# A change to a kernel

A Trainium2 kernel in raw Bass. Each change is traced through the code before it is run; then its result is given, and at the end why.

## The inputs

From the reference program:

~~~python
D_MODEL = 4096
BATCH = 1
SEQ = 256
DEPTH = 1
HGRN_HEADS = 16
HGRN_KEY_DIM = 128
HGRN_VAL_DIM = 128
HGRN_KEY_WIDTH = HGRN_HEADS * HGRN_KEY_DIM
HGRN_VAL_WIDTH = HGRN_HEADS * HGRN_VAL_DIM
CHUNK = 64
CONV_WIDTH = 2048
CONV_GROUPS = 16
CONV_K = 3
SPLIT_SIZES = (
    HGRN_KEY_WIDTH,
    HGRN_KEY_WIDTH,
    HGRN_VAL_WIDTH,
    HGRN_VAL_WIDTH,
    CONV_WIDTH,
    CONV_WIDTH,
    CONV_WIDTH,
    CONV_WIDTH,
    D_MODEL,
    D_MODEL,
)
IN_COLS = sum(SPLIT_SIZES)
EPS = 1e-6
kernel_name = "hgrn2_shortconv_gated_hybrid"
_drawn_inputs = setup_inputs
def setup_inputs(seed: int = 0) -> dict:
    key = jax.random.key(seed)
    ks = jax.random.split(key, 12)
    f32 = jnp.float32
    x = jax.random.normal(ks[0], (BATCH, SEQ, D_MODEL), f32)
    norm_w = 1.0 + 0.02 * jax.random.normal(ks[1], (DEPTH, D_MODEL), f32)
    w_in = jax.random.normal(ks[2], (DEPTH, D_MODEL, IN_COLS), f32) * D_MODEL ** -0.5
    lb_logits = 0.5 * jax.random.normal(ks[3], (DEPTH + 1, HGRN_KEY_WIDTH), f32)
    hgrn_norm_w = 1.0 + 0.02 * jax.random.normal(ks[4], (DEPTH, HGRN_VAL_DIM), f32)
    conv_w = jax.random.normal(ks[5], (DEPTH, CONV_K, CONV_WIDTH), f32) * CONV_K ** -0.5
    w_branch_a = jax.random.normal(ks[6], (DEPTH, HGRN_VAL_WIDTH, D_MODEL), f32) * HGRN_VAL_WIDTH ** -0.5
    w_branch_b = jax.random.normal(ks[7], (DEPTH, CONV_WIDTH, D_MODEL), f32) * CONV_WIDTH ** -0.5
    gate_bias = 0.01 * jax.random.normal(ks[8], (DEPTH, 2, D_MODEL), f32)
    w_out = jax.random.normal(ks[9], (DEPTH, D_MODEL, D_MODEL), f32) * D_MODEL ** -0.5
    final_norm_w = 1.0 + 0.02 * jax.random.normal(ks[10], (D_MODEL,), f32)
    return {"x": x, "norm_w": norm_w, "w_in": w_in, "lb_logits": lb_logits,
            "hgrn_norm_w": hgrn_norm_w, "conv_w": conv_w, "w_branch_a": w_branch_a,
            "w_branch_b": w_branch_b, "gate_bias": gate_bias, "w_out": w_out,
            "final_norm_w": final_norm_w}
def setup_inputs(seed=0):
    import zlib
    import numpy as np
    out = dict(_drawn_inputs(seed))
    spreads = {}
    factors = {'norm_w': 3.142, 'hgrn_norm_w': 64.0, 'gate_bias': 25.331, 'final_norm_w': 8.137}
    for name, (base, spread) in spreads.items():
        noise = np.random.default_rng([zlib.crc32(name.encode()), seed]).standard_normal(out[name].shape)
        drawn = base * np.exp(spread * noise) if base else spread * noise
        out[name] = __import__('jax').numpy.asarray(drawn.astype(out[name].dtype))
    for name, factor in factors.items():
        out[name] = (out[name] * factor).astype(out[name].dtype)
    return out
~~~

## The kernel

This version passes the check below. Parts that the changes do not touch are left out, as marked.

~~~python
import concourse.bass as bass
from concourse import mybir
from contextlib import ExitStack
F32 = mybir.dt.float32
F32R = mybir.dt.float32r
U32 = mybir.dt.uint32
ALU = mybir.AluOpType
ACT = mybir.ActivationFunctionType
AX = mybir.AxisListType
P = 128
T = 256
D = 4096
KT = D // P
BW = 2048
KB = BW // P
GW = 256
KC = 4
RING = 4
CD, CB = KT // KC, KB // KC
NP = BW // GW
NG = D // GW
XW = KC * P
XC = 1024
EARLY = 2
SLOTS = 16
LEVELS = (1, 2, 4, 8, 16, 32, 64, 128)
EPS = 1e-6
A_Q, A_F, A_I, A_G, C_B, C_C, C_H, C_G = (BW * n for n in range(8))
G_A, G_B = 8 * BW, 8 * BW + D
HGRN_GROUPS = (A_F, A_Q, A_I, A_G)
CONV_GROUPS = (C_G, C_C, C_H, C_B)
X_AHEAD = ((4, 5), (6,), (7,), ())
TURNS_BRANCH = 4 * CD // RING
TURNS_MERGE = (2 * CD + 2 * CB) // RING
TURNS_OUT = 2 * CD // RING
CONV_TURN = NP * TURNS_BRANCH
MERGE_TURN = 2 * CONV_TURN
OUT_TURN = MERGE_TURN + NG * TURNS_MERGE
CONV_GROUP = 4 * NP
MERGE_GROUP = 2 * CONV_GROUP
OUT_GROUP = MERGE_GROUP + 4 * NG
def build(nc, x, norm_w, w_in, lb_logits, hgrn_norm_w, conv_w, w_branch_a, w_branch_b,
          gate_bias, w_out, final_norm_w, out):
    ctx = ExitStack()
    with ctx:
        def sb(name, shape, dt=F32):
            return ctx.enter_context(nc.sbuf_tensor(name, shape, dt))
        def at(name, shape, offset, dt=F32):
            return nc.alloc_sbuf_tensor_at(name, shape, dt, offset=offset)
        def sem(name):
            return ctx.enter_context(nc.semaphore(name))
        base = (nc.sbuf_base + 31) // 32 * 32
        region_u = base
        region_y = region_u + KT * 2 * T * 4
        region_m = region_y + 2 * KB * 2 * T * 4
        region_end = region_m + KT * T * 4
        ctx.enter_context(nc.sbuf_tensor("arena", [P, (region_end - nc.sbuf_base + 3) // 4], F32))
        U = at("U", [P, KT, 2 * T], region_u, F32R)
        Y = at("Y", [P, 2 * KB, 2 * T], region_y, F32R)
        XS = at("XS", [P, 2, D], region_y)
        H = at("H", [P, 2, D], region_y)
        XR = at("XR", [P, 2, D], region_y + 2 * D * 4)
        MRG = at("MRG", [P, KT, T], region_m)
        FW = at("FW", [P, D], region_m)
        SQA = at("SQA", [P, XW], region_m)
        SQD = at("SQD", [P, XW], region_m + 4 * XW)
        VEC1 = at("VEC1", [P, P], region_m + 8 * XW)
        VEC2 = at("VEC2", [P, P], region_m + 8 * XW + 4 * P)
        ONES = at("ONES", [P, P], region_m + 8 * XW + 8 * P)
        W2 = 2 * T
        names = ["F", "V", "G", "SF", "SG", "PRE", "K", "SUF"]
        F, V, G, SF, SG, PRE, K, SUF = [at(n, [P, W2], region_m + 4 * W2 * i)
                                        for i, n in enumerate(names)]
        QX = at("QX", [P, 4, 192], region_m + 4 * W2 * len(names))
        QC = at("QC", [P, W2], region_m + 4 * W2 * len(names))
        scr = region_m + 4 * W2 * len(names) + 16 * 192
        KL = at("KL", [P, 2, W2], scr)
        UP = at("UP", [P, 2, T + 2], scr)
        QR = at("QR", [P, 2, T], scr + 16 * T)
        AD = at("AD", [P, 4, P], scr + 24 * T)
        AO = at("AO", [P, 2, P], scr + 32 * T)
        O = at("O", [P, W2], scr + 36 * T)
        O2 = at("O2", [P, W2], scr + 44 * T)
        RAW = [sb(f"RAW{i}", [P, KC, GW]) for i in range(RING)]
        WS = [sb(f"WS{i}", [P, KC, 2 * GW], F32R) for i in range(RING)]
        SM = [sb(f"SM{i}", [P, 2, T]) for i in range(2)]
        GA, GB, Z = [sb(n, [P, W2]) for n in ("GA", "GB", "Z")]
        MASK = sb("MASK", [P, 6 * 64])
        IDN = sb("IDN", [P, P])
        RB = sb("RB", [P, T])
        VT1 = sb("VT1", [P, P])
        VT2 = sb("VT2", [P, 49])
        LB = sb("LB", [P, 16])
        OMLB = sb("OMLB", [P, 16])
        LT = sb("LT", [P, 48])
        SSQ = sb("SSQ", [P, 2, NG])
        ST = sb("ST", [P, 20])
        RS = sb("RS", [P, 5, 4])
        EPT = sb("EPT", [P, 1])
        NW, HW0 = VT1[:, 0:KT], VT2[:, 48:49]
        PS = [ctx.enter_context(nc.psum_tensor(f"PS{i}", [P, 2, 512], F32)) for i in range(2)]
        SC = [ctx.enter_context(nc.psum_tensor(f"SC{i}", [P, 512], F32)) for i in range(2)]
        OB = ctx.enter_context(nc.psum_tensor("OB", [P, 512], F32))
        SS = ctx.enter_context(nc.psum_tensor("SS", [P, 512], F32))
        XB = [b[:, 0:T] for b in (PS[1][:, 0, :], PS[1][:, 1, :], SC[0], SC[1], OB, SS)]
        EPS_WRITTEN, IDN_WRITTEN, N_CONSTS = 1, 3, 19
        raw_loaded = [sem(f"raw_loaded{i}") for i in range(RING)]
        hi_ready = sem("hi_ready")
        lo_ready = sem("lo_ready")
        w_used = sem("w_used")
        small_out = sem("small_out")
        drained = sem("drained")
        x_loaded = [sem(f"x_loaded{i}") for i in range(CD)]
        vec_loaded = sem("vec_loaded")
        consts = sem("consts")
        x_sq = sem("x_sq")
        x_var = sem("x_var")
        x_std = sem("x_std")
        x_rstd = sem("x_rstd")
        x_spread = sem("x_spread")
        vec_turned = sem("vec_turned")
        vec_out = sem("vec_out")
        lb_shift = sem("lb_shift")
        lb_exp = sem("lb_exp")
        lb_ready = sem("lb_ready")
        x_turned = sem("x_turned")
        u_hi = sem("u_hi")
        u_ready = sem("u_ready")
# ... lines 129 to 138 left out
        merge_gate = sem("merge_gate")
# ... lines 140 to 150 left out
        stored = sem("stored")
        OUT_PIECES = [(0, 0, out_dve, 1), (1, 0, out_dve, 2), (0, 1, out_act, 1), (1, 1, out_dve, 3),
                      (0, 2, out_dve, 4), (1, 2, out_act, 2), (0, 3, out_dve, 5), (1, 3, out_act, 3)]
        block = ctx.enter_context(nc.Block())
        @block.sync
        def _(sp):
            def load_x(j):
                cols = slice(j * XW, (j + 1) * XW)
                sp.dma_start(XS[:, :, cols], x[0, :, cols].rearrange("(b p) c -> p b c", p=P)).then_inc(x_loaded[j], 16)
            def load(w, rows, col, turn, s, free=True):
                src = w[rows * KC * P:(rows + 1) * KC * P, bass.ds(col, GW)]
                if free:
                    sp.wait_ge(lo_ready, RING * turn + s - (RING - 1))
                sp.dma_start(RAW[s][:, :, :], src.rearrange("(k p) c -> p k c", p=P)).then_inc(raw_loaded[s], 16)
            def column(i, col):
                return i * GW + col if col else (i + 1) * GW - GW
            def branch(i, cols, turn0, first=False):
                for n, col in enumerate(cols):
                    col = column(i, col)
                    for c in range(CD):
                        if first and n == 0:
                            for j in ((c,) if c < RING else X_AHEAD[c - RING]):
                                load_x(j)
                        load(w_in[0], c, col, turn0 + TURNS_BRANCH * i + (n * CD + c) // RING, c % RING,
                             free=not (first and n == 0 and c < RING))
            branch(0, HGRN_GROUPS, 0, first=True)
            with sp.Fori(1, NP) as i:
                branch(i, HGRN_GROUPS, 0)
            with sp.Fori(0, NP) as i:
                branch(i, CONV_GROUPS, CONV_TURN)
            with sp.Fori(0, NG) as i:
                turn = MERGE_TURN + TURNS_MERGE * i
                for n, col in enumerate((G_A, G_B)):
                    col = column(i, col)
                    for c in range(CD):
                        load(w_in[0], c, col, turn + (n * CD + c) // RING, c % RING)
                col = column(i, 0)
                for n, w in enumerate((w_branch_a, w_branch_b)):
                    for c in range(CB):
                        load(w[0], c, col, turn + (2 * CD + n * CB + c) // RING, c % RING)
            with sp.Fori(0, NG // 2) as i:
                for n in range(2):
                    col = column(i * 2 + n, 0)
                    for c in range(CD):
                        load(w_out[0], c, col, OUT_TURN + TURNS_OUT * i + (n * CD + c) // RING, c % RING)
                    if n == 0:
                        sp.wait_ge(w_used, RING * OUT_TURN)
                        sp.wait_ge(m_ready, CD)
                    cols = bass.ds(col, GW)
                    sp.dma_start(XR[:, :, cols], x[0, :, cols].rearrange("(b p) c -> p b c", p=P)).then_inc(xr_loaded[n], 16)
                    sp.dma_start(FW[:, cols], final_norm_w[cols].partition_broadcast(P)).then_inc(xr_loaded[n], 16)
            for half, c, done, count in OUT_PIECES:
                sp.wait_ge(done, count)
                cols = slice(c * XC, (c + 1) * XC)
                sp.dma_start(out[0, half * P:(half + 1) * P, cols], H[:, half, cols]).then_inc(stored, 16)
            sp.wait_ge(stored, 16 * len(OUT_PIECES))
        @block.gpsimd
        def _(pool):
            pool.memset(EPT[:, :], EPS).then_inc(consts, 1)
            pool.memset(IDN[:, :], 0.0).then_inc(consts, 1)
            pool.wait_ge(consts, 2)
            pool.affine_select(out=IDN[:, :], in_=IDN[:, :], compare_op=ALU.not_equal, fill=1.0, base=0,
                               pattern=[[-1, P]], channel_multiplier=1).then_inc(consts, 1)
            pool.memset(MASK[:, :], 1.0).then_inc(consts, 1)
            pool.memset(ONES[:, :], 1.0).then_inc(consts, 1)
            pool.memset(AD[:, :, :], 0.0).then_inc(consts, 1)
            pool.memset(KL[:, :, :], 0.0).then_inc(consts, 1)
            pool.wait_ge(consts, 7)
            for n, m in enumerate(LEVELS[:6]):
                v = MASK[:, n * 64:(n + 1) * 64].rearrange("p (j r) -> p j r", r=m)
                pool.affine_select(out=v, in_=v, compare_op=ALU.is_ge, fill=0.0, base=0,
                                   pattern=[[-2 * m, 64 // m], [0, m]], channel_multiplier=1).then_inc(consts, 1)
                pool.wait_ge(consts, 8 + 2 * n)
                pool.affine_select(out=v, in_=v, compare_op=ALU.is_ge, fill=0.0, base=m - 1,
                                   pattern=[[2 * m, 64 // m], [0, m]], channel_multiplier=-1).then_inc(consts, 1)
        @block.scalar
        def _(act):
            act.dma_start(VEC1[0:32, :], norm_w.rearrange("a (k p) -> (a k) p", p=P)).then_inc(vec_loaded, 16)
            act.dma_start(VEC1[32:64, :], lb_logits.rearrange("a (k p) -> (a k) p", p=P)).then_inc(vec_loaded, 16)
            act.dma_start(VEC1[64:128, :], gate_bias.rearrange("a b (k p) -> (a b k) p", p=P)).then_inc(vec_loaded, 16)
            act.dma_start(VEC2[0:48, :], conv_w.rearrange("a b (k p) -> (a b k) p", p=P)).then_inc(vec_loaded, 16)
            act.dma_start(VEC2[48:49, :], hgrn_norm_w).then_inc(vec_loaded, 16)
            act.wait_ge(consts, EPS_WRITTEN)
            act.activation(ST[:, 19:20], EPT[:, :], ACT.Sqrt)
            def hi(turn, s, free=True):
                act.wait_ge(raw_loaded[s], turn * 16 + 16)
                if free:
                    act.wait_ge(w_used, RING * turn + s - (RING - 1))
                act.activation(WS[s][:, :, 0:GW], RAW[s][:, :, :], ACT.Copy).then_inc(hi_ready, 1)
            def small_half(group, chunks, par, free=True, positions=False):
                act.wait_ge(w_used, chunks)
                if free:
                    act.wait_ge(drained, group - 1)
                if positions:
                    for b in range(2):
                        op = act.activation(SM[par][:, b, :], PS[par][:, b, T:2 * T], ACT.Copy, scale=ST[:, 12 + b:13 + b])
                    op.then_inc(small_out, 1)
                else:
                    act.activation(SM[par][:, :, :], PS[par][:, :, T:2 * T], ACT.Copy).then_inc(small_out, 1)
            act.wait_ge(vec_out, 1)
            for c in range(CD):
                for k in range(KC * c, KC * (c + 1)):
                    act.wait_ge(x_turned, k + 1)
                    act.activation(U[:, k, 0:T], XB[k % len(XB)], ACT.Copy, scale=NW[:, k:k + 1]).then_inc(u_hi, 1)
                hi(c // RING, c % RING, free=c >= RING)
                act.wait_ge(x_loaded[c], 16)
                act.drain()
                act.activation(SQA[:, :], XS[:, 0, c * XW:(c + 1) * XW], ACT.Square,
                               accum_out=SSQ[:, 0, c:c + 1]).then_inc(x_sq, 1)
            act.wait_ge(x_var, 1)
            act.activation(ST[:, 10:12], ST[:, 8:10], ACT.Sqrt, bias=EPT[:, :], scale=1.0 / D).then_inc(x_std, 1)
            act.wait_ge(lb_shift, 1)
            act.activation(LT[:, 0:32], LT[:, 0:32], ACT.Exp).then_inc(lb_exp, 1)
            def attention(a, slot):
                if slot == 1:
                    act.wait_ge(drained, 4 * a + 4)
                    act.activation(SG[:, :], G[:, :], ACT.Sigmoid).then_inc(gate_g, 1)
                if slot == 11:
                    act.wait_ge(o_done, a + 1)
                    for g in range(4):
                        act.activation(O2[:, g * P:(g + 1) * P], OB[:, g * P:(g + 1) * P], ACT.Square,
                                       accum_out=RS[:, 4, g:g + 1])
                    act.drain()
                    act.activation(RS[:, 0, :], RS[:, 4, :], ACT.Sqrt, bias=EPT[:, :],
                                   scale=1.0 / P).then_inc(std_ready, 1)
            def gates(i):
                for h in range(2):
                    one = bass.ds(i * 2 + h, 1)
                    act.activation(PRE[:, h * T:(h + 1) * T], SF[:, h * T:(h + 1) * T], ACT.Identity,
                                   scale=OMLB[:, one], bias=LB[:, one])
                act.drain()
                act.activation(K[:, :], PRE[:, :], ACT.Copy, scale=-1.0, bias=1.0).then_inc(gate_f, 1)
            def branch(i, turn0, group0, a=None, first=False, is_conv=False):
                for slot in range(SLOTS):
                    for c in (2 * slot, 2 * slot + 1):
                        if not (first and slot < EARLY):
                            hi(turn0 + TURNS_BRANCH * i + c // RING + 1, c % RING)
                    if a is not None:
                        attention(a, slot)
                    if slot == 5:
                        act.wait_ge(drained, group0 + 4 * i + 1)
                        op = act.activation(SF[:, :], F[:, :], ACT.Sigmoid)
                        if is_conv:
                            op.then_inc(gate_f, 1)
                    if slot == 14 and not is_conv:
                        act.drain()
                        if a is None:
                            act.wait_ge(lb_ready, 1)
                        else:
                            act.wait_ge(level_ready, 8 * a + 8)
                        gates(i)
                    if slot % 4 == 3:
                        n = slot // 4
                        small_half(group0 + 4 * i + n, RING * (turn0 + TURNS_BRANCH * i) + CD * (n + 1), n % 2, free=not (first and n < 2), positions=n == 2 and not is_conv)
            branch(0, 0, 0, first=True)
            with act.Fori(1, NP) as i:
# ... lines 307 to 310 left out
            def merge(i, last=False):
# ... lines 312 to 314 left out
                for c in range(2 * CD + 2 * CB):
                    hi(turn + c // RING, c % RING)
                    if c in (CD + 2, 2 * CD + 2):
                        n = c // CD - 1
                        act.wait_ge(drained, group + n + 1)
                        for t in range(2):
                            gate = (GA, GB)[n][:, t * T:(t + 1) * T]
                            act.activation(gate, gate, ACT.Sigmoid,
                                           bias=VT1[:, bass.ds(i * 2 + (64 + n * KT + t), 1)]).then_inc(merge_gate, 1)
                    if c == CD - 1:
                        small_half(group, chunks + c + 1, 0)
                    if c == 2 * CD - 1:
                        small_half(group + 1, chunks + c + 1, 1)
                    if last and c > 2 * CD:
                        split_merged(c - 2 * CD - 1)
                    if c == 2 * CD + CB - 1:
# ... lines 331 to 333 left out
            def split_merged(n):
                act.wait_ge(w_used, RING * OUT_TURN - 2 * CB)
                act.wait_ge(merged, 2 * n + 2)
                act.activation(U[:, KC * n:KC * (n + 1), 0:T], MRG[:, KC * n:KC * (n + 1), :], ACT.Copy).then_inc(m_hi, 1)
# ... lines 338 to 341 left out
            def output(i, last=False):
                for n in range(2):
                    for c in range(CD if not (last and n == 1) else RING):
                        hi(OUT_TURN + TURNS_OUT * i + (n * CD + c) // RING + 1, c % RING)
                    if last and n == 1:
                        act.activation(ST[:, 19:20], EPT[:, :], ACT.Sqrt)
                    small_half(OUT_GROUP + 2 * i + n, RING * (OUT_TURN + TURNS_OUT * i) + CD * (n + 1), n)
                    act.wait_ge(h_ready, 2 * i + n + 1)
                    for b in range(2):
                        act.activation(SM[n][:, b, :], (GA, GB)[n][:, b * T:(b + 1) * T], ACT.Square,
                                       accum_out=SSQ[:, b, bass.ds(i * 2 + n, 1)]).then_inc(h_sq, 1)
            with act.Fori(0, NG // 2 - 1) as i:
                output(i)
            output(NG // 2 - 1, last=True)
            act.wait_ge(tail_var, 1)
            act.activation(ST[:, 10:12], ST[:, 8:10], ACT.Sqrt, bias=EPT[:, :], scale=1.0 / D).then_inc(tail_std, 1)
            act.wait_ge(tail_rstd, 1)
            for half, c, done, _ in OUT_PIECES:
                if done is out_act:
                    piece = H[:, half, c * XC:(c + 1) * XC]
                    act.activation(piece, piece, ACT.Copy, scale=ST[:, 12 + half:13 + half]).then_inc(out_act, 1)
        @block.vector
        def _(dve):
            channels, positions = "1/rms in the free axis", "1/rms on the partitions"
            def after():
                dve.drain()
            def rstd(r, std, var, tmp):
                dve.reciprocal(r, std)
                after()
                dve.tensor_tensor(tmp, r, r, ALU.mult)
                after()
                dve.tensor_tensor(tmp, tmp, var, ALU.mult)
                after()
                dve.tensor_scalar(tmp, tmp, -0.5, 1.5, ALU.mult, ALU.add)
                after()
                return dve.tensor_tensor(r, r, tmp, ALU.mult)
            dve.wait_ge(vec_turned, 1)
            dve.tensor_copy(VT1[:, :], SC[0][:, 0:P])
            dve.tensor_copy(VT2[:, :], SC[0][:, P:P + 49]).then_inc(vec_out, 1)
            after()
            def lo(turn, s):
                dve.wait_ge(hi_ready, RING * turn + s + 1)
                dve.tensor_tensor(WS[s][:, :, GW:2 * GW], RAW[s][:, :, :], WS[s][:, :, 0:GW],
                                  ALU.subtract).then_inc(lo_ready, 1)
            for c in range(CD):
                for k in range(KC * c, KC * (c + 1)):
                    dve.wait_ge(u_hi, k + 1)
                    dve.scalar_tensor_tensor(U[:, k, T:2 * T], XB[k % len(XB)], NW[:, k:k + 1], U[:, k, 0:T],
                                             ALU.mult, ALU.subtract).then_inc(u_ready, 1)
                lo(c // RING, c % RING)
                piece = XS[:, 1, c * XW:(c + 1) * XW]
                dve.wait_ge(x_loaded[c], 16)
                dve.tensor_tensor_reduce(out=SQD[:, :], in0=piece, in1=piece, scale=1.0, scalar=0.0,
                                         op0=ALU.mult, op1=ALU.add, accum_out=SSQ[:, 1, c:c + 1])
                after()
            dve.wait_ge(x_sq, CD)
            dve.tensor_reduce(ST[:, 8:10], SSQ[:, :, 0:CD], AX.X, ALU.add).then_inc(x_var, 1)
            after()
            dve.tensor_scalar(ST[:, 14:16], ST[:, 8:10], 1.0 / D, EPS, ALU.mult, ALU.add)
            dve.wait_ge(x_std, 1)
            after()
            rstd(ST[:, 12:14], ST[:, 10:12], ST[:, 14:16], ST[:, 16:18])
            after()
            for b in range(2):
                op = dve.tensor_scalar(GA[:, b * P:(b + 1) * P], IDN[:, :], ST[:, 12 + b:13 + b], None, ALU.mult)
            op.then_inc(x_rstd, 1)
            dve.tensor_tensor(LT[:, 32:48], VT1[:, 32:48], VT1[:, 48:64], ALU.max)
            after()
            dve.tensor_tensor(LT[:, 0:16], VT1[:, 32:48], LT[:, 32:48], ALU.subtract)
            dve.tensor_tensor(LT[:, 16:32], VT1[:, 48:64], LT[:, 32:48], ALU.subtract).then_inc(lb_shift, 1)
            dve.wait_ge(consts, N_CONSTS)
            dve.wait_ge(lb_exp, 1)
            dve.tensor_tensor(LT[:, 32:48], LT[:, 0:16], LT[:, 16:32], ALU.add)
            after()
            dve.reciprocal(LT[:, 32:48], LT[:, 32:48])
            after()
            dve.tensor_tensor(LB[:, :], LT[:, 0:16], LT[:, 32:48], ALU.mult)
            after()
            dve.tensor_scalar(OMLB[:, :], LB[:, :], -1.0, 1.0, ALU.mult, ALU.add).then_inc(lb_ready, 1)
            def drain_group(dst, group, par, norm=None):
                big, small = PS[par][:, :, 0:T], SM[par][:, :, :]
                if dst.shape[1] == 4:
                    dst = dst.rearrange("p (t h) x -> p t h x", t=2)
                    big, small = [v.rearrange("p t (h x) -> p t h x", h=2) for v in (big, small)]
                dve.wait_ge(small_out, group + 1)
                if norm is positions:
                    for b in range(2):
                        op = dve.scalar_tensor_tensor(dst[:, b, :], big[:, b, :], ST[:, 12 + b:13 + b],
                                                      small[:, b, :], ALU.mult, ALU.add)
                elif norm is channels:
                    dve.tensor_tensor(small, big, small, ALU.add)
                    after()
                    factor = RB[:, :].unsqueeze(1).broadcast_to([P, 2, T])
                    if len(small.shape) == 4:
                        factor = factor.rearrange("p t (h x) -> p t h x", h=2)
                    op = dve.tensor_tensor(dst, small, factor, ALU.mult)
                else:
                    op = dve.tensor_tensor(dst, big, small, ALU.add)
                op.then_inc(drained, 1)
            def pair(t):
                return t[:, :].rearrange("p (t n) -> p t n", t=2)
            def store_y(y, kt):
                ys = Y[:, bass.ds(kt, 2), :]
                dve.tensor_copy(ys[:, :, 0:T], y)
                after()
                dve.tensor_tensor(ys[:, :, T:2 * T], y, ys[:, :, 0:T], ALU.subtract).then_inc(y_ready, 1)
            def halves(t, m):
                v = t.rearrange("p (n two m) -> p n two m", two=2, m=m)
                return v[:, :, 0, :], v[:, :, 1, :]
# ... lines 451 to 479 left out
            def consume(a, n):
                m = LEVELS[n]
                if m == P:
                    dve.tensor_copy(AO[:, :, :], SC[n % 2][:, 0:T].rearrange("p (h t) -> p h t", h=2)).then_inc(level_read, 1)
                    return
                after()
                if m == P // 2:
                    dve.tensor_copy(AD[0:m, :, m:P], SC[n % 2][0:m, 0:T].rearrange("p (g t) -> p g t", g=4)).then_inc(level_read, 1)
                    return
                dst = AD[:, :, :].rearrange("p g (j two r) -> p g j two r", two=2, r=m)[:, :, :, 1, :]
# ... lines 490 to 505 left out
            def attention(a, slot):
                if slot == 0:
                    dve.wait_ge(gate_f, a + 1)
                if 2 <= slot < 10:
                    consume(a, slot - 2)
                if slot < 8:
                    produce(slot)
                if slot == 12:
                    dve.wait_ge(std_ready, a + 1)
                    dve.tensor_scalar(RS[:, 1, :], RS[:, 4, :], 1.0 / P, EPS, ALU.mult, ALU.add)
                    after()
                    rstd(RS[:, 2, :], RS[:, 0, :], RS[:, 1, :], RS[:, 3, :])
                    after()
                    dve.tensor_tensor(O[:, :].rearrange("p (g e) -> p g e", g=4),
                                      OB[:, :].rearrange("p (g e) -> p g e", g=4),
                                      RS[:, 2, :].unsqueeze(2).broadcast_to([P, 4, P]), ALU.mult).then_inc(o_ready, 1)
                if slot == 15:
                    dve.wait_ge(gate_g, a + 1)
                    dve.wait_ge(o_turned, a + 1)
                    dve.tensor_scalar(O[:, :], SS[:, :], HW0, None, ALU.mult)
                    dve.tensor_tensor(SG[:, :], SG[:, :], G[:, :], ALU.mult)
                    after()
                    dve.tensor_tensor(O[:, :], O[:, :], SG[:, :], ALU.mult)
                    after()
                    store_y(pair(O), a * 2)
            def conv(i, slot):
# ... lines 532 to 538 left out
                if slot == 13:
                    for j in range(3):
                        for t in range(2):
                            tap = VT2[:, bass.ds(i * 2 + (16 * j + t), 1)]
                            acc = K[:, t * T:(t + 1) * T]
                            if j == 0:
                                dve.tensor_scalar(acc, UP[:, t, j:T + j], tap, None, ALU.mult)
                            else:
                                dve.scalar_tensor_tensor(acc, UP[:, t, j:T + j], tap, acc, ALU.mult, ALU.add)
                        after()
            def branch(i, turn0, group0, a=None, first=False, is_conv=False):
                for slot in range(SLOTS):
                    for c in (2 * slot, 2 * slot + 1):
                        if a is not None and c == 2 * slot + 1 and 2 <= slot < 10:
                            dve.wait_ge(level_done, 8 * a + slot - 1)
                        if not (first and slot < EARLY):
                            lo(turn0 + TURNS_BRANCH * i + c // RING + 1, c % RING)
                    if a is not None:
                        attention(a, slot)
                    if is_conv:
                        conv(i, slot)
                    if slot % 4 == 3:
                        n = slot // 4
                        after()
                        if n == 2 and a is not None:
                            dve.wait_ge(o_done, a + 1)
                        if first and n == 0:
                            dve.wait_ge(x_spread, 1)
                            dve.tensor_copy(RB[:, :], SC[0][:, 0:T])
                            after()
                        q = pair(QC) if is_conv else QX[:, :, 0:P]
                        drain_group((pair(F), q, pair(V), pair(G))[n], group0 + 4 * i + n, n % 2,
                                    norm=positions if n == 2 and not is_conv else channels)
                        after()
                if is_conv:
                    dve.tensor_tensor(K[:, :], K[:, :], G[:, :], ALU.mult)
                    after()
                    dve.tensor_tensor(K[:, :], K[:, :], SF[:, :], ALU.mult)
                    after()
                    store_y(pair(K), i * 2 + KB)
                    after()
            branch(0, 0, 0, first=True)
            with dve.Fori(1, NP) as i:
                branch(i, 0, 0, a=i - 1)
# ... lines 583 to 585 left out
            def split_merged(n):
                dve.wait_ge(m_hi, n + 1)
                k = slice(KC * n, KC * (n + 1))
                dve.tensor_tensor(U[:, k, T:2 * T], MRG[:, k, :], U[:, k, 0:T], ALU.subtract).then_inc(m_ready, 1)
            def merge(i, last=False):
                turn = MERGE_TURN + TURNS_MERGE * i + 1
                group = MERGE_GROUP + 4 * i
                out2 = MRG[:, bass.ds(i * 2, 2), :]
                for c in range(2 * CD + 2 * CB):
# ... lines 595 to 601 left out
                    if c == 2 * CD + CB - 1:
                        drain_group(pair(Z), group + 2, 0)
                        after()
                        dve.wait_ge(merge_gate, 4 * i + 2)
                        dve.tensor_tensor(out2, pair(GA), pair(Z), ALU.mult)
                        after()
                drain_group(pair(Z), group + 3, 1)
                after()
                dve.wait_ge(merge_gate, 4 * i + 4)
                dve.tensor_tensor(Z[:, :], GB[:, :], Z[:, :], ALU.mult)
                after()
                dve.tensor_tensor(out2, out2, pair(Z), ALU.add).then_inc(merged, 1)
                after()
            with dve.Fori(0, NG - 1) as i:
                merge(i)
            merge(NG - 1, last=True)
            split_merged(CD - 1)
            def output(i, first=False, last=False):
                for n in range(2):
                    for c in range(CD if not (last and n == 1) else RING):
# ... lines 622 to 628 left out
                    dve.wait_ge(xr_loaded[n], i * 32 + 32)
                    dve.tensor_tensor(h, h, XR[:, :, cols], ALU.add).then_inc(h_ready, 1)
                    after()
                    fw = FW[:, cols].unsqueeze(1).broadcast_to([P, 2, GW])
# ... lines 633 to 637 left out
            dve.wait_ge(h_sq, 2 * NG)
            dve.tensor_reduce(ST[:, 8:10], SSQ[:, :, :], AX.X, ALU.add).then_inc(tail_var, 1)
            after()
            dve.tensor_scalar(ST[:, 14:16], ST[:, 8:10], 1.0 / D, EPS, ALU.mult, ALU.add)
            dve.wait_ge(tail_std, 1)
            after()
            rstd(ST[:, 12:14], ST[:, 10:12], ST[:, 14:16], ST[:, 16:18]).then_inc(tail_rstd, 1)
            after()
            for half, c, done, _ in OUT_PIECES:
                if done is out_dve:
                    piece = H[:, half, c * XC:(c + 1) * XC]
                    dve.tensor_scalar(piece, piece, ST[:, 12 + half:13 + half], None, ALU.mult).then_inc(out_dve, 1)
        @block.tensor
        def _(pe):
            pe.wait_ge(consts, IDN_WRITTEN)
            pe.wait_ge(vec_loaded, 80)
            pe.transpose(SC[0][:, 0:P], VEC1[:, :], IDN[:, :])
            pe.transpose(SC[0][:, P:P + 49], VEC2[0:49, :], IDN[0:49, 0:49]).then_inc(vec_turned, 1)
            pe.wait_ge(vec_out, 1)
            def turn_x(k):
                if k % KC == 0:
                    pe.wait_ge(x_loaded[k // KC], 16)
                if k >= len(XB):
                    pe.wait_ge(u_ready, k - len(XB) + 1)
                for b in range(2):
                    op = pe.transpose(XB[k % len(XB)][:, b * P:(b + 1) * P], XS[:, b, k * P:(k + 1) * P], IDN[:, :])
                op.then_inc(x_turned, 1)
            for k in range(KC):
                turn_x(k)
            def split_product(bank, stat_hi, stat_lo, both, first, last):
                def with_lo(stop):
                    return pe.matmul(bank[:, T:2 * T], stat_lo, both[:, 0:T], start=False, stop=stop,
                                     skip_group_check=True)
                if not first:
                    with_lo(False)
                op = pe.matmul(bank, stat_hi, both, start=first, stop=last, skip_group_check=True)
                return with_lo(False) if first else op
            def channels(par, s, rhs, k0, n_tiles):
                for k in range(KC):
                    for t in range(2):
                        op = split_product(PS[par][:, t, :], WS[s][:, k, t * P:(t + 1) * P],
                                           WS[s][:, k, GW + t * P:GW + (t + 1) * P], rhs[:, k0 + k, :],
                                           k0 + k == 0, k0 + k == n_tiles - 1)
                return op
            def positions(par, s, lhs, k0, n_tiles):
                for k in range(KC):
                    for b in range(2):
                        op = split_product(PS[par][:, b, :], lhs[:, k0 + k, b * P:(b + 1) * P],
                                           lhs[:, k0 + k, T + b * P:T + (b + 1) * P], WS[s][:, k, :],
                                           k0 + k == 0, k0 + k == n_tiles - 1)
                return op
            def attention(a, c):
                if c % 2 == 0 and 4 <= c < 20:
                    n = (c - 4) // 2
                    pe.wait_ge(level_ready, 8 * a + (n + 1))
                    if n >= 2:
                        pe.wait_ge(level_read, 8 * a + (n - 1))
                    if n == 7:
                        for h in range(2):
                            op = pe.matmul(SC[n % 2][:, h * P:(h + 1) * P], KL[:, n % 2, h * T:h * T + P],
                                           QR[:, n % 2, h * P:(h + 1) * P], start=True, stop=True)
                    else:
                        for g in range(4):
                            out = SC[n % 2][0:P - LEVELS[n], g * 64:(g + 1) * 64]
                            k_side = KL[:, n % 2, g * P:(g + 1) * P - LEVELS[n]]
                            q_side = QR[:, n % 2, g * 64:(g + 1) * 64]
                            if n == 0:
                                out = (SC[0], SS)[g // 2][:, g % 2 * 192:(g % 2 + 1) * 192]
                                k_side, q_side = K[:, g * P:(g + 1) * P], QX[:, g, :]
                            op = pe.matmul(out, k_side, q_side, start=True, stop=True)
                    op.then_inc(level_done, 1)
                if c == 22:
                    pe.wait_ge(level_read, 8 * a + 8)
                    for h in range(2):
                        v = [V[:, b * T + h * P:b * T + (h + 1) * P] for b in range(2)]
                        o = [OB[:, h * T + b * P:h * T + (b + 1) * P] for b in range(2)]
                        pe.matmul(o[0], AD[:, 2 * h, :], v[0], start=True, stop=True)
                        pe.matmul(o[1], AO[:, h, :], v[0], start=True, stop=False)
                        op = pe.matmul(o[1], AD[:, 2 * h + 1, :], v[1], start=False, stop=True)
                    op.then_inc(o_done, 1)
                if c == 27:
                    pe.wait_ge(o_ready, a + 1)
                    for g in range(4):
                        op = pe.transpose(SS[:, g * P:(g + 1) * P], O[:, g * P:(g + 1) * P], IDN[:, :])
                    op.then_inc(o_turned, 1)
            def group(turn, n0, n_chunks, mode, operand, k_start, par, gidx, free=True, u_wait=None, a=None):
                if free:
                    pe.wait_ge(drained, gidx - 1)
                for c in range(n_chunks):
                    if u_wait is not None and u_wait[0] is u_ready:
                        for k in range(KC * (c + 1), min(KC * (c + 2), KT)):
                            turn_x(k)
                    if u_wait is not None:
                        pe.wait_ge(u_wait[0], u_wait[1] * (c + 1))
                    at_chunk = n0 + c
                    pe.wait_ge(lo_ready, RING * (turn + at_chunk // RING) + at_chunk % RING + 1)
                    op = mode(par, at_chunk % RING, operand[:, k_start:k_start + n_chunks * KC, :], c * KC,
                              n_chunks * KC)
                    op.then_inc(w_used, 1)
                    if a is not None:
                        attention(a, at_chunk)
                    if u_wait is None and not free and n0 == CD and c == 0:
                        pe.wait_ge(x_rstd, 1)
                        pe.matmul(SC[0][:, 0:T], ONES[:, :], GA[:, 0:T], start=True, stop=True).then_inc(x_spread, 1)
            def branch(i, turn0, group0, modes, a=None, first=False):
                for n in range(4):
                    group(turn0 + TURNS_BRANCH * i, n * CD, CD, modes[n], U, 0, n % 2, group0 + 4 * i + n,
                          free=not (first and n < 2), u_wait=(u_ready, KC) if first and n == 0 else None, a=a)
            hgrn = (channels, channels, positions, channels)
            branch(0, 0, 0, hgrn, first=True)
            with pe.Fori(1, NP) as i:
                branch(i, 0, 0, hgrn, a=i - 1)
# ... lines 750 to 752 left out
            with pe.Fori(0, NG) as i:
# ... lines 754 to 758 left out
                group(turn, 2 * CD + CB, CB, channels, Y, KB, 1, g + 3)
            def output(i, first=False):
                for n in range(2):
                    group(OUT_TURN + TURNS_OUT * i, n * CD, CD, positions, U, 0, n, OUT_GROUP + 2 * i + n,
                          u_wait=(m_ready, 1) if first and n == 0 else None)
            output(0, first=True)
            with pe.Fori(1, NG // 2) as i:
                output(i)
_INS = ["x", "norm_w", "w_in", "lb_logits", "hgrn_norm_w", "conv_w", "w_branch_a", "w_branch_b",
        "gate_bias", "w_out", "final_norm_w"]
def kernel(**inputs):
# ... lines 770 to 775 left out
    for name in _INS:
        a = np.ascontiguousarray(inputs[name])
        arrays[f"in_{name}"] = a
        args.append(nc.dram_tensor(f"in_{name}", a.shape, mb.dt.from_np(a.dtype), kind="ExternalInput").ap())
    out = nc.dram_tensor("out_dram", (1, T, D), F32, kind="ExternalOutput").ap()
# ... lines 781 to 784 left out
~~~

## The check

Each version is built for the chip and then run in the instruction-level simulator with its race detector on. The run must end, and the outputs must be finite and agree with the reference within bounds. A version can fail by a data race, a semaphore race, a deadlock, NaN or inf, wrong values, a read of memory that it has not written, or a refusal by the build. The simulator fills memory that was never written with NaN and refuses most reads of bytes that still belong to an earlier tile. The race detector takes semaphore waits and drains, with what follows from them, as order. Queue order serves between TensorE's matmuls and transposes, except in the row-tile case below; on another engine it does not order a compute instruction's write after an earlier compute instruction's read, whatever the distance. It also counts as data races, when nothing orders them, two engines on one PSUM bank and 32-partition quadrant, reads included; two matmuls from different row tiles of one tiling mode into one bank and quadrant; and two Pool instructions in which different Q7 cores both read or both write the same 16 partitions, the cores being counted from each operand's start partition. A wait on an engine's compute instruction covers its earlier compute instructions. Most reads of SBUF or PSUM bytes last written under another tensor's name are refused, padding included.

## Change 1, to the kernel above

~~~diff
--- before.py
+++ after.py
@@ -67,6 +67,7 @@
         VEC1 = at("VEC1", [P, P], region_m + 8 * XW)
         VEC2 = at("VEC2", [P, P], region_m + 8 * XW + 4 * P)
         ONES = at("ONES", [P, P], region_m + 8 * XW + 8 * P)
+        VEC0 = at("VEC0", [KT, P], region_m + 8 * XW + 12 * P)
         W2 = 2 * T
         names = ["F", "V", "G", "SF", "SG", "PRE", "K", "SUF"]
         F, V, G, SF, SG, PRE, K, SUF = [at(n, [P, W2], region_m + 4 * W2 * i)
@@ -88,7 +89,8 @@
         MASK = sb("MASK", [P, 6 * 64])
         IDN = sb("IDN", [P, P])
         RB = sb("RB", [P, T])
-        VT1 = sb("VT1", [P, P])
+        NW = sb("NW", [P, KT])
+        VT1 = sb("VT1", [P, 96])
         VT2 = sb("VT2", [P, 49])
         LB = sb("LB", [P, 16])
         OMLB = sb("OMLB", [P, 16])
@@ -97,7 +99,7 @@
         ST = sb("ST", [P, 20])
         RS = sb("RS", [P, 5, 4])
         EPT = sb("EPT", [P, 1])
-        NW, HW0 = VT1[:, 0:KT], VT2[:, 48:49]
+        HW0 = VT2[:, 48:49]
         PS = [ctx.enter_context(nc.psum_tensor(f"PS{i}", [P, 2, 512], F32)) for i in range(2)]
         SC = [ctx.enter_context(nc.psum_tensor(f"SC{i}", [P, 512], F32)) for i in range(2)]
         OB = ctx.enter_context(nc.psum_tensor("OB", [P, 512], F32))
@@ -111,6 +113,9 @@
         small_out = sem("small_out")
         drained = sem("drained")
         x_loaded = [sem(f"x_loaded{i}") for i in range(CD)]
+        gain_loaded = sem("gain_loaded")
+        gain_turned = sem("gain_turned")
+        gain_out = sem("gain_out")
         vec_loaded = sem("vec_loaded")
         consts = sem("consts")
         x_sq = sem("x_sq")
@@ -119,7 +124,6 @@
         x_rstd = sem("x_rstd")
         x_spread = sem("x_spread")
         vec_turned = sem("vec_turned")
-        vec_out = sem("vec_out")
         lb_shift = sem("lb_shift")
         lb_exp = sem("lb_exp")
         lb_ready = sem("lb_ready")
@@ -154,6 +158,7 @@
         block = ctx.enter_context(nc.Block())
         @block.sync
         def _(sp):
+            sp.dma_start(VEC0[:, :], norm_w.rearrange("a (k p) -> (a k) p", p=P)).then_inc(gain_loaded, 16)
             def load_x(j):
                 cols = slice(j * XW, (j + 1) * XW)
                 sp.dma_start(XS[:, :, cols], x[0, :, cols].rearrange("(b p) c -> p b c", p=P)).then_inc(x_loaded[j], 16)
@@ -225,9 +230,8 @@
                                    pattern=[[2 * m, 64 // m], [0, m]], channel_multiplier=-1).then_inc(consts, 1)
         @block.scalar
         def _(act):
-            act.dma_start(VEC1[0:32, :], norm_w.rearrange("a (k p) -> (a k) p", p=P)).then_inc(vec_loaded, 16)
-            act.dma_start(VEC1[32:64, :], lb_logits.rearrange("a (k p) -> (a k) p", p=P)).then_inc(vec_loaded, 16)
-            act.dma_start(VEC1[64:128, :], gate_bias.rearrange("a b (k p) -> (a b k) p", p=P)).then_inc(vec_loaded, 16)
+            act.dma_start(VEC1[0:32, :], lb_logits.rearrange("a (k p) -> (a k) p", p=P)).then_inc(vec_loaded, 16)
+            act.dma_start(VEC1[32:96, :], gate_bias.rearrange("a b (k p) -> (a b k) p", p=P)).then_inc(vec_loaded, 16)
             act.dma_start(VEC2[0:48, :], conv_w.rearrange("a b (k p) -> (a b k) p", p=P)).then_inc(vec_loaded, 16)
             act.dma_start(VEC2[48:49, :], hgrn_norm_w).then_inc(vec_loaded, 16)
             act.wait_ge(consts, EPS_WRITTEN)
@@ -247,7 +251,7 @@
                     op.then_inc(small_out, 1)
                 else:
                     act.activation(SM[par][:, :, :], PS[par][:, :, T:2 * T], ACT.Copy).then_inc(small_out, 1)
-            act.wait_ge(vec_out, 1)
+            act.wait_ge(gain_out, 1)
             for c in range(CD):
                 for k in range(KC * c, KC * (c + 1)):
                     act.wait_ge(x_turned, k + 1)
@@ -257,10 +261,6 @@
                 act.drain()
                 act.activation(SQA[:, :], XS[:, 0, c * XW:(c + 1) * XW], ACT.Square,
                                accum_out=SSQ[:, 0, c:c + 1]).then_inc(x_sq, 1)
-            act.wait_ge(x_var, 1)
-            act.activation(ST[:, 10:12], ST[:, 8:10], ACT.Sqrt, bias=EPT[:, :], scale=1.0 / D).then_inc(x_std, 1)
-            act.wait_ge(lb_shift, 1)
-            act.activation(LT[:, 0:32], LT[:, 0:32], ACT.Exp).then_inc(lb_exp, 1)
             def attention(a, slot):
                 if slot == 1:
                     act.wait_ge(drained, 4 * a + 4)
@@ -287,6 +287,12 @@
                             hi(turn0 + TURNS_BRANCH * i + c // RING + 1, c % RING)
                     if a is not None:
                         attention(a, slot)
+                    if first and slot == 3:
+                        act.wait_ge(x_var, 1)
+                        act.activation(ST[:, 10:12], ST[:, 8:10], ACT.Sqrt, bias=EPT[:, :], scale=1.0 / D).then_inc(x_std, 1)
+                    if first and slot == 6:
+                        act.wait_ge(lb_shift, 1)
+                        act.activation(LT[:, 0:32], LT[:, 0:32], ACT.Exp).then_inc(lb_exp, 1)
                     if slot == 5:
                         act.wait_ge(drained, group0 + 4 * i + 1)
                         op = act.activation(SF[:, :], F[:, :], ACT.Sigmoid)
@@ -320,7 +326,7 @@
                         for t in range(2):
                             gate = (GA, GB)[n][:, t * T:(t + 1) * T]
                             act.activation(gate, gate, ACT.Sigmoid,
-                                           bias=VT1[:, bass.ds(i * 2 + (64 + n * KT + t), 1)]).then_inc(merge_gate, 1)
+                                           bias=VT1[:, bass.ds(i * 2 + (32 + n * KT + t), 1)]).then_inc(merge_gate, 1)
                     if c == CD - 1:
                         small_half(group, chunks + c + 1, 0)
                     if c == 2 * CD - 1:
@@ -375,9 +381,8 @@
                 dve.tensor_scalar(tmp, tmp, -0.5, 1.5, ALU.mult, ALU.add)
                 after()
                 return dve.tensor_tensor(r, r, tmp, ALU.mult)
-            dve.wait_ge(vec_turned, 1)
-            dve.tensor_copy(VT1[:, :], SC[0][:, 0:P])
-            dve.tensor_copy(VT2[:, :], SC[0][:, P:P + 49]).then_inc(vec_out, 1)
+            dve.wait_ge(gain_turned, 1)
+            dve.tensor_copy(NW[:, :], SC[0][:, 0:KT]).then_inc(gain_out, 1)
             after()
             def lo(turn, s):
                 dve.wait_ge(hi_ready, RING * turn + s + 1)
@@ -394,30 +399,36 @@
                 dve.tensor_tensor_reduce(out=SQD[:, :], in0=piece, in1=piece, scale=1.0, scalar=0.0,
                                          op0=ALU.mult, op1=ALU.add, accum_out=SSQ[:, 1, c:c + 1])
                 after()
-            dve.wait_ge(x_sq, CD)
-            dve.tensor_reduce(ST[:, 8:10], SSQ[:, :, 0:CD], AX.X, ALU.add).then_inc(x_var, 1)
-            after()
-            dve.tensor_scalar(ST[:, 14:16], ST[:, 8:10], 1.0 / D, EPS, ALU.mult, ALU.add)
-            dve.wait_ge(x_std, 1)
-            after()
-            rstd(ST[:, 12:14], ST[:, 10:12], ST[:, 14:16], ST[:, 16:18])
-            after()
-            for b in range(2):
-                op = dve.tensor_scalar(GA[:, b * P:(b + 1) * P], IDN[:, :], ST[:, 12 + b:13 + b], None, ALU.mult)
-            op.then_inc(x_rstd, 1)
-            dve.tensor_tensor(LT[:, 32:48], VT1[:, 32:48], VT1[:, 48:64], ALU.max)
-            after()
-            dve.tensor_tensor(LT[:, 0:16], VT1[:, 32:48], LT[:, 32:48], ALU.subtract)
-            dve.tensor_tensor(LT[:, 16:32], VT1[:, 48:64], LT[:, 32:48], ALU.subtract).then_inc(lb_shift, 1)
-            dve.wait_ge(consts, N_CONSTS)
-            dve.wait_ge(lb_exp, 1)
-            dve.tensor_tensor(LT[:, 32:48], LT[:, 0:16], LT[:, 16:32], ALU.add)
-            after()
-            dve.reciprocal(LT[:, 32:48], LT[:, 32:48])
-            after()
-            dve.tensor_tensor(LB[:, :], LT[:, 0:16], LT[:, 32:48], ALU.mult)
-            after()
-            dve.tensor_scalar(OMLB[:, :], LB[:, :], -1.0, 1.0, ALU.mult, ALU.add).then_inc(lb_ready, 1)
+            def x_rms():
+                dve.wait_ge(x_sq, CD)
+                dve.tensor_reduce(ST[:, 8:10], SSQ[:, :, 0:CD], AX.X, ALU.add).then_inc(x_var, 1)
+                after()
+                dve.tensor_scalar(ST[:, 14:16], ST[:, 8:10], 1.0 / D, EPS, ALU.mult, ALU.add)
+                dve.wait_ge(x_std, 1)
+                after()
+                rstd(ST[:, 12:14], ST[:, 10:12], ST[:, 14:16], ST[:, 16:18])
+                after()
+                for b in range(2):
+                    op = dve.tensor_scalar(GA[:, b * P:(b + 1) * P], IDN[:, :], ST[:, 12 + b:13 + b], None, ALU.mult)
+                op.then_inc(x_rstd, 1)
+            def lower_bounds():
+                dve.wait_ge(vec_turned, 1)
+                dve.tensor_copy(VT1[:, :], SC[1][:, 0:96])
+                dve.tensor_copy(VT2[:, :], SC[1][:, 96:145])
+                after()
+                dve.tensor_tensor(LT[:, 32:48], VT1[:, 0:16], VT1[:, 16:32], ALU.max)
+                after()
+                dve.tensor_tensor(LT[:, 0:16], VT1[:, 0:16], LT[:, 32:48], ALU.subtract)
+                dve.tensor_tensor(LT[:, 16:32], VT1[:, 16:32], LT[:, 32:48], ALU.subtract).then_inc(lb_shift, 1)
+                dve.wait_ge(consts, N_CONSTS)
+                dve.wait_ge(lb_exp, 1)
+                dve.tensor_tensor(LT[:, 32:48], LT[:, 0:16], LT[:, 16:32], ALU.add)
+                after()
+                dve.reciprocal(LT[:, 32:48], LT[:, 32:48])
+                after()
+                dve.tensor_tensor(LB[:, :], LT[:, 0:16], LT[:, 32:48], ALU.mult)
+                after()
+                dve.tensor_scalar(OMLB[:, :], LB[:, :], -1.0, 1.0, ALU.mult, ALU.add).then_inc(lb_ready, 1)
             def drain_group(dst, group, par, norm=None):
                 big, small = PS[par][:, :, 0:T], SM[par][:, :, :]
                 if dst.shape[1] == 4:
@@ -553,6 +564,8 @@
                             dve.wait_ge(level_done, 8 * a + slot - 1)
                         if not (first and slot < EARLY):
                             lo(turn0 + TURNS_BRANCH * i + c // RING + 1, c % RING)
+                    if first and slot == 6:
+                        lower_bounds()
                     if a is not None:
                         attention(a, slot)
                     if is_conv:
@@ -563,6 +576,7 @@
                         if n == 2 and a is not None:
                             dve.wait_ge(o_done, a + 1)
                         if first and n == 0:
+                            x_rms()
                             dve.wait_ge(x_spread, 1)
                             dve.tensor_copy(RB[:, :], SC[0][:, 0:T])
                             after()
@@ -650,10 +664,8 @@
         @block.tensor
         def _(pe):
             pe.wait_ge(consts, IDN_WRITTEN)
-            pe.wait_ge(vec_loaded, 80)
-            pe.transpose(SC[0][:, 0:P], VEC1[:, :], IDN[:, :])
-            pe.transpose(SC[0][:, P:P + 49], VEC2[0:49, :], IDN[0:49, 0:49]).then_inc(vec_turned, 1)
-            pe.wait_ge(vec_out, 1)
+            pe.wait_ge(gain_loaded, 16)
+            pe.transpose(SC[0][:, 0:KT], VEC0[:, :], IDN[0:KT, 0:KT]).then_inc(gain_turned, 1)
             def turn_x(k):
                 if k % KC == 0:
                     pe.wait_ge(x_loaded[k // KC], 16)
@@ -736,7 +748,10 @@
                     op.then_inc(w_used, 1)
                     if a is not None:
                         attention(a, at_chunk)
-                    if u_wait is None and not free and n0 == CD and c == 0:
+                    if u_wait is None and not free and c == 1:
+                        pe.wait_ge(vec_loaded, 64)
+                        pe.transpose(SC[1][:, 0:96], VEC1[0:96, :], IDN[0:96, 0:96])
+                        pe.transpose(SC[1][:, 96:145], VEC2[0:49, :], IDN[0:49, 0:49]).then_inc(vec_turned, 1)
                         pe.wait_ge(x_rstd, 1)
                         pe.matmul(SC[0][:, 0:T], ONES[:, :], GA[:, 0:T], start=True, stop=True).then_inc(x_spread, 1)
             def branch(i, turn0, group0, modes, a=None, first=False):
~~~

### Trace

1. The diff, hunk by hunk.
   - `VEC0`: new [32, 128] at `region_m + 8*XW + 12*P`.
   - `NW`: own tensor [P, 32]. `VT1` shrinks from 128 to 96 columns. `HW0` is unchanged.
   - Semaphores `gain_loaded`, `gain_turned`, `gain_out` are added; `vec_out` is removed.
   - SP: first instruction loads `norm_w` into `VEC0`.
   - ACT: `VEC1` rows become 0:32 (lb_logits) and 32:96 (gate_bias), so four increments of `vec_loaded`. The wait on `vec_out` becomes one on `gain_out`. `x_std` moves to slot 3 and `lb_exp` to slot 6 of the first branch. The bias index 64 becomes 32.
   - DVE: the prologue copies `SC[0][:, 0:KT]` to `NW`. The rms and lower-bound blocks become `x_rms()` (slot 3) and `lower_bounds()` (slot 6), the latter copying from `SC[1]`.
   - PE: one transpose of `VEC0` into `SC[0][:, 0:32]`; the wait on `vec_out` goes. The other transposes move into `group` at `c == 1`, into `SC[1]`, before the `x_spread` matmul.

2. Placement. With XW = 512 and P = 128, relative to `region_m`: SQA 0–2047, SQD 2048–4095, VEC1 4096–4607, VEC2 4608–5119, ONES 5120–5631, VEC0 5632–6143. Does VEC0 touch a live tensor? F is 0–2047, V 2048–4095, G 4096–6143. VEC0 lies inside G, which is first written by `drain_group` at slot 15 of the first branch. DVE has waited on `gain_turned`, `x_spread` and `vec_turned` by then, so every PE read of VEC0, ONES and VEC1/2 is covered. NW 32 + VT1 96 equals the old 128 columns; no growth.

3. Are all rows read by the transposes written? VEC0's 32 rows come from `norm_w` (1×32 rows), behind `gain_loaded` 16. VEC1 0:32 is 2×16 rows, 32:96 is 2×32 rows; VEC2 is 48 + 1. Four DMAs give 64, and PE waits for `vec_loaded` 64. Nothing unwritten is read. PSUM destinations are fp32, and 96 + 49 = 145 columns fit one bank.

4. Indices. `VT1[:, 0:16]` and `16:32` are the two lb rows; the gate bias starts at 32, and `32 + n*KT + t` with i*2 up to 30 ends at 32+32+1+30 = 95. In range.

5. Does `c == 1` fire exactly once? `not free` holds only for n = 0 and 1 of the first branch; n = 0 has `u_wait` set. So it fires only in group 1, at chunk 9.

6. Deadlock over the moved rms? At slot 3 ACT does `hi` for c = 6, 7: turn 2, s = 2, 3, chunks 10 and 11, needing `w_used` 7 and 8, both met by group 0. DVE does `lo` 10 and 11, then `x_rms` raises `x_var`. ACT gives `x_std`, DVE raises `x_rstd`. PE, which needed only `lo_ready` 10 to reach the point, then does the matmul and raises `x_spread`. The chain ends. At slot 6 ACT's `hi` 16 and 17 need `w_used` 13 and 14; group 1 needs only `lo` up to 16, raised through slot 5. DVE at slot 6 finds `vec_turned` already 1, since it precedes `x_spread` on PE. `lb_shift` and `lb_exp` pair up. `consts` reaches 7 + 12 = 19. No cycle.

7. The removed prologue block on ACT/DVE: waits that went with it. F at slot 3 overlays SQA, written by ACT; `x_rms` waits `x_sq` 8 before `drain_group` writes F. `ST[:, 12:14]` is read by ACT at slot 11 after `drained` 1, which follows `rstd`. `lb_ready` is still awaited by ACT at slot 14. The VT1 bias reads in merge follow ACT's `lb_shift` wait, after the DVE copies and a drain. These hold.

8. `SC[1]` reuse: XB[3] is `SC[1]`, used by k = 3, 9, 15, 21, 27. Before chunk 9 PE has waited `u_ready` 32 in group 0, whose increments come from DVE after ACT's `u_hi`. So the new transposes overwrite nothing still being read. Later attention use follows DVE's later `level_ready`; `produce` is left out, but the `SC[1]` copy precedes it in DVE's drained stream.

9. The PE prologue, where a wait was removed. The lines are now:
   `pe.wait_ge(gain_loaded, 16)`
   `pe.transpose(SC[0][:, 0:KT], VEC0[:, :], IDN[0:KT, 0:KT]).then_inc(gain_turned, 1)`
   followed directly by `for k in range(KC): turn_x(k)`.
   XB is PS[1] bank 0, PS[1] bank 1, SC[0], SC[1], OB, SS. So k = 2 writes `SC[0][:, 0:256]`, covering columns 0–31 that hold the transposed gain. On DVE: `dve.wait_ge(gain_turned, 1)` then `dve.tensor_copy(NW[:, :], SC[0][:, 0:KT]).then_inc(gain_out, 1)`. Is the copy ordered before turn_x(2)?
   - turn_x(0) waits `x_loaded[0]` 16. SP issues that load with no wait on any engine.
   - turn_x(1), (2), (3): `k % KC` is not 0, so no load wait; `k >= len(XB)` is false, so no `u_ready` wait.
   - `gain_out` is waited only by ACT, in `act.wait_ge(gain_out, 1)`, ahead of its own XB reads. PE never waits on it, and nothing between the transpose and turn_x(2) comes from ACT or DVE.
   So the DVE read of `SC[0]` columns 0–31 and the PE write of the same bytes are unordered. The old `pe.wait_ge(vec_out, 1)` was what ordered them.

10. Could data arrival save it? `x_loaded[0]` is a DMA count that says nothing about DVE. The Trainium skill's PSUM page says a TensorE write and a VectorE read of one bank and quadrant at once raise a collision, without arbitration. So even apart from the overlapping columns this is a bank conflict, in all four quadrants. On a late copy NW would hold x values, a further consequence.

11. Weighing. Steps 2 to 8 close: bounds, coverage, the cycle check and reuse of `SC[1]`. Step 9 does not close: no semaphore orders DVE's read of `SC[0]` with turn_x(2), and the detector goes by order from waits, not by timing. It is also the earliest use of PSUM after the gain transpose. Wrong values are possible only as its consequence. The forecast is a data race on `SC[0]` between DVE's NW copy and PE's transpose for k = 2.

Verdict before the run: it fails with a data race (chance of passing: 4 in 100).

### Result

The version failed with a data race.

~~~text
PsumBankConflict: PSUM bank conflict (core 0): PE WRITE(SC0) and the earlier DVE READ(SC0) both use PSUM bank 4, partitions 0-31, and nothing orders them: the earlier instruction is DVE instruction #1 and engine PE is only synchronized with DVE instructions through #0.
Prior Instruction I-2592 : DVE TensorCopy wait:S[gain_turned]>=1 out=[dt.float32@NW_set:[[32, 128], [1, 32]]] in=[dt.float32@SC0_set:[[512, 128], [1, 32]]]  update:S[gain_out]++1
Current Instruction I-4143 :  PE Matmult out=[dt.float32@SC0_set:[[512, 128], [1, 128]]] in=[dt.float32@IDN_set:[[128, 128], [1, 128]], dt.float32@XS_51_set+256:[[8192, 128], [1, 128]]] start_tensor_calc=True stop_tensor_calc=True is_transpose=True tile_size=(128, 128) tile_position=(0, 0) 
~~~

## Trying a fix

Step 9 found it: `PE Matmult` I-4143 is `turn_x(2)`, unordered after DVE copy I-2592, instruction #1, on `SC0`, bank 4. PE must wait for `gain_out`. Likewise, moving `N_CONSTS` to slot 6 strips the `x_spread` matmul's order after Pool's `ONES` memset; PE needs that wait too.

~~~diff
--- before.py
+++ after.py
@@ -667,4 +667,5 @@
             pe.wait_ge(gain_loaded, 16)
             pe.transpose(SC[0][:, 0:KT], VEC0[:, :], IDN[0:KT, 0:KT]).then_inc(gain_turned, 1)
+            pe.wait_ge(gain_out, 1)
             def turn_x(k):
                 if k % KC == 0:
@@ -753,4 +754,5 @@
                         pe.transpose(SC[1][:, 0:96], VEC1[0:96, :], IDN[0:96, 0:96])
                         pe.transpose(SC[1][:, 96:145], VEC2[0:49, :], IDN[0:49, 0:49]).then_inc(vec_turned, 1)
+                        pe.wait_ge(consts, N_CONSTS)
                         pe.wait_ge(x_rstd, 1)
                         pe.matmul(SC[0][:, 0:T], ONES[:, :], GA[:, 0:T], start=True, stop=True).then_inc(x_spread, 1)
~~~

DVE raises `gain_out` on its `NW` copy, needing only `gain_turned`, so the first wait orders every `turn_x` without a cycle. Formerly `lo_ready` 9 followed the `consts` wait; now `lower_bounds` runs after the matmul, so PE waits itself for 7 + 12 = 19. Pool waits on nobody else, and no increment follows the nineteenth. No storage is added. The remaining risk is another order lost among the left-out lines. Chance of passing: 92 in 100.

The patched version passed the check.

The pass confirms that the two waits together suffice; neither hunk was tested alone, no run reported the `ONES` race, and the patched version was not run on a chip. The patch cures. "PE must wait for `gain_out`" is too strong: a bank outside `XB` would do. The first wait also holds back `turn_x(0)` and `turn_x(1)`, which write other banks; a wait before k = 2 would do. For `ONES`, `consts` 5 suffices.

## Why change 1 failed

The deciding rule comes from the check and the Trainium skill's PSUM page: two engines on one bank and quadrant need an order. `pe.wait_ge(vec_out, 1)` supplied it before. For `ONES`, the rule is that a read on another engine needs a wait covering the write; PE formerly had it through DVE's `lo_ready`. A run on a chip could go wrong: colliding reads return wrong data, and a late copy would load x values into `NW`.

The trace in hindsight. The forecast was right. Step 9 decided it: it found the removed wait and the pair that the run reported.

False is step 11's "Steps 2 to 8 close: bounds, coverage". Step 7's list of waits omits `dve.wait_ge(consts, N_CONSTS)`. It formerly stood before the `lo` that raises `lo_ready` 9, which PE awaited before reading `ONES`. With the change, `x_spread` precedes it, and PE holds only `consts` 3, while the memset of `ONES` is the fifth increment. That second race, read from the code and reported by no run, was missed; the patched version removes it with its added PE wait on `consts`. Step 11 is also wrong to call the pair "the earliest use of PSUM after the gain transpose": `turn_x(0)` and `turn_x(1)` write the two banks of `PS[1]` before k = 2 writes `SC[0]`. Its "Wrong values are possible only as its consequence" is false too: a matmul that read `ONES` before the memset would give a wrong `RB` as well.

The slot 3 and slot 6 counts recount correctly. Step 8 flags the left-out `produce`. The failing run settles the `SC[0]` doubt only.

To carry over. When a wait is removed or moved later, list every buffer it ordered on each engine downstream, including reads covered only through another engine's semaphore. For each, find an order that remains, add a wait, or remove the conflict, as by another bank.
